# A change to a kernel

A Trainium2 kernel in raw Bass. Each change is traced through the code before it is run; then its result is given, and at the end why.

## The inputs

From the reference program:

~~~python
D_MODEL = 2048
BATCH = 1
SEQ = 256
DEPTH = 2
HEAD_DIM = 128
MIX_WIDTH = 2048
Q_BLOCK = 128
ROPE_THETA = 10000.0
EPS = 1e-6
MASKED = -1e30
FORCED = 1e9
NSA_HEADS = 8
NSA_KV_GROUPS = 2
NSA_CMP_LEN = 32
NSA_CMP_STRIDE = 16
NSA_CMP_HIDDEN = 256
NSA_SEL_LEN = 64
NSA_SEL_TOPN = 16
NSA_WINDOW = 512
DIFF_HEADS = 4
DIFF_QK_DIM = 64
DIFF_V_DIM = 128
DSA_HEADS = 12
DSA_KV_HEADS = 4
IDX_HEADS = 16
IDX_DIM = 64
DSA_TOPK_MAX = 256
MEM_HEADS = 4
MEM_LEN = 256
EVEN_SPLITS = (
    NSA_HEADS * HEAD_DIM,
    6 * NSA_KV_GROUPS * HEAD_DIM,
    NSA_HEADS * 3,
    NSA_HEADS * HEAD_DIM,
    DIFF_HEADS * 2 * DIFF_QK_DIM,
    DIFF_HEADS * 2 * DIFF_QK_DIM,
    DIFF_HEADS * DIFF_V_DIM,
    DIFF_HEADS * DIFF_V_DIM,
    MEM_HEADS * HEAD_DIM,
    MEM_HEADS * HEAD_DIM,
)
EVEN_IN = sum(EVEN_SPLITS)
ODD_IN = sum(ODD_SPLITS)
DEPTH_2 = 1
POOL_WIDTH = 1024
POOL_WINDOWS = (2, 4, 8, 16)
POOL_GROUPS = len(POOL_WINDOWS)
POOL_GROUP = POOL_WIDTH // POOL_GROUPS
def setup_inputs(seed=0):
    out = dict(first_inputs(seed))
    for name, value in second_inputs(seed + 1).items():
        if name != "x":
            out[name + "_2"] = value
    return out
def setup_inputs(seed=0):
    import zlib
    import numpy as np
    out = dict(_drawn_inputs(seed))
    spreads = {}
    factors = {'norm_gain': 3.049,
     'mem_norm_gain': 8.0,
     'mem_qk_gain': 8.0,
     'nsa_qk_gain': 8.0,
     'diff_qk_gain': 5.539,
     'diff_lambda': 7.103,
     'diff_subln_gain': 6.381,
     'dsa_qk_gain': 8.0,
     'g_mix_2': 4.806,
     'g_cross_2': 8.0,
     'g_mem_2': 8.0,
     'g_ffn_2': 64.0,
     'g_final_2': 7.839}
    for name, (base, spread) in spreads.items():
        noise = np.random.default_rng([zlib.crc32(name.encode()), seed]).standard_normal(out[name].shape)
        drawn = base * np.exp(spread * noise) if base else spread * noise
        out[name] = __import__('jax').numpy.asarray(drawn.astype(out[name].dtype))
    for name, factor in factors.items():
        out[name] = (out[name] * factor).astype(out[name].dtype)
    return out
~~~

## The kernel

This version passes the check below. Parts that the changes do not touch are left out, as marked.

~~~python
import math
from contextlib import ExitStack
import concourse.bass as bass
from concourse import mybir
import numpy as np
F32 = mybir.dt.float32
F32R = mybir.dt.float32r
BF16 = mybir.dt.bfloat16
I32 = mybir.dt.int32
U32 = mybir.dt.uint32
ALU = mybir.AluOpType
ACT = mybir.ActivationFunctionType
AX = mybir.AxisListType.X
P = 128
D = 2048
S = 256
NT = S // P
KC = D // P
# ... lines 19 to 23 left out
COLS = 512
STEP_A, STEP_CI = 432, 368
N_CMP, CMP_STRIDE, CMP_LEN, CMP_HID = 15, 16, 32, 256
# ... lines 27 to 68 left out
class Item:
    def __init__(self, src, shape):
        self.src, self.shape = src, shape
        self.size = int(np.prod(shape))
# ... lines 73 to 75 left out
def build_in(nc, A, out, ctx):
# ... lines 77 to 80 left out
    ps = ctx.enter_context(nc.psum_tensor("ps", [P, 8, 512], F32))
# ... lines 82 to 84 left out
    hT_hi, hT_lo = hT[:, :, 0], hT[:, :, 1]
    raw = sb("raw", [P, RAW, 2048])
    w_hi = sb("w_hi", [P, 2, 2048], F32R)
    w_lo = sb("w_lo", [P, 2, 2048], F32R)
# ... lines 89 to 109 left out
    lo_done = sem("lo_done")
    item_used = sem("item_used")
    evac_act = sem("evac_act")
    evac_dve = sem("evac_dve")
# ... lines 114 to 124 left out
    turn_dve = sem("turn_dve")
# ... lines 126 to 137 left out
    mem_in = sem("mem_in")
# ... lines 139 to 169 left out
    items = []
    evacs = [(0, 0)]
    class Gemm:
        def __init__(self, w, c0, c1, dst, step=COLS):
            self.step = step
            self.first = len(items) // 4
            self.dst = dst
            self.widths = []
            self.act0, self.dve0 = evacs[-1]
            self.adds = dst is None
            for c in range(c0, c1, step):
                n = min(step, c1 - c)
                self.widths.append(n)
                evacs.append((evacs[-1][0] + (not self.adds), evacs[-1][1] + 1))
# ... lines 184 to 189 stand in the diff
    MQT = [W(15616, 4, S), W(14496, 4, S)]
    MKV, MKV1 = W(4096, NT, 512), W(5120, NT, 512)
    MV1, MK1 = W(13568, NT, 512), W(14592, 4, S)
    B_PROJ = W(4096, NT, 2048)
# ... lines 194 to 201 left out
    IQT, IKZ = W(14496, 8, S), W(16544, 2, S)
    def part(name, k):
        return A[f"{name}.{k}"]
    g_memkv = [None, None]
    g_m = [None, None]
    g_out = [None, None]
    g_memkv[0] = Gemm(part("mem_w_kv", 0), 0, 1024, ("split2", MKV, MV[0]))
    g_memkv[1] = Gemm(part("mem_w_kv", 1), 0, 1024, ("split2", MKV1, MV1))
    g_m[0] = Gemm(part("even_w", EM), 0, EVEN_IN - EM, M_PROJ)
    g_b = Gemm(part("even_w", EB), 0, EM - EB, B_PROJ)
    g_a = Gemm(part("even_w", 0), 0, EA_Z, A_PROJ, STEP_A)
    g_az = Gemm(part("even_w", EA_Z), 0, EB - EA_Z, A_PROJ[:, :, EA_Z:EB])
    cmp_first = len(items) // 4
# ... lines 215 to 229 stand in the diff
    COUNT = W(16384, NT, S)
    XQT, XKT = W(8192, 4, S), W(9216, 4, S)
    g_xk = Gemm(part("w_ck_2", 0), 0, 512, XKV[:, :, 0:512])
    g_xv = Gemm(part("w_cv_2", 0), 0, 512, XKV[:, :, 512:1024])
    g_xq = Gemm(part("w_cq_2", 0), 0, 512, XQ)
    co_first = len(items) // 4
    co_dve0 = evacs[-1][1]
    evacs.append((evacs[-1][0], evacs[-1][1] + 4))
    for j in range(4):
        items.append(Item(A["w_co_2"][j], (4, 512)))
    pq_first = len(items) // 4
    pq_act0, pq_dve0 = evacs[-1]
    evacs.append((evacs[-1][0] + 4, evacs[-1][1] + 4))
    for g in range(4):
        for j in range(4):
            items.append(Item(A["w_pq_2"][g, j], (4, 512)))
    n_static = len(items)
    QTR = 32
    PARTS = E1 // QTR
    order = [("U", 0), ("U", 1)]
    for q in range(PARTS):
        order.append(("V", q))
        if q + 2 < PARTS:
            order.append(("U", q + 2))
# ... lines 254 to 257 left out
    turn_counts = [(0, 0)]
    class Turn:
        def __init__(self, blocks, split=False, dve_only=False):
            self.first, self.blocks, self.split = len(turn_counts) - 1, blocks, split
            for b, (_, outs) in enumerate(blocks):
                a, d = turn_counts[-1]
                n = len(outs)
                if split:
                    turn_counts.append((a + n, d + n))
                elif (self.first + b) % 2 == 0 and not dve_only:
                    turn_counts.append((a + n, d))
                else:
                    turn_counts.append((a, d + n))
    def head_turn(srcs, dst, scale=None):
        blocks = []
        for h in range(0, len(srcs), 2):
            n = min(2, len(srcs) - h)
            blocks.append(([srcs[h + i][:, t] for i in range(n) for t in range(NT)],
                           [(dst[:, h:h + n], (0, P), (0, n * S), scale)]))
        return Turn(blocks)
    def row_turn(src, gain, chunks=KC, at=0):
# ... lines 279 to 285 left out
    class Attention:
        def __init__(self, us, aside=False):
            self.aside = aside
            self.first, self.units = len(units), us
            units.extend(us)
            self.depth = 1 if aside else 2
            for n, u in enumerate(us, self.first):
                u["bank"], u["banks"] = (4 + n % 2, 2) if aside else ((4, 5, 2, 3)[n % 4], 4)
    PB = W(SCR, 2, 2, S)
    PTB = W(SCR + 1024, 2, 4, P)
# ... lines 296 to 308 left out
    plan = {}
# ... lines 310 to 417 left out
    PQT = W(0, KC, S)
# ... lines 419 to 446 left out
    def _(sp):
        for c, landing in ((0, mem_half), (D // 2, mem_in)):
            for t in range(NT):
                sp.dma_start(Y[:, t, c:c + D // 2], A["mem"][t * P:(t + 1) * P, c:c + D // 2]).then_inc(landing, 16)
        for n in range(n_static):
# ... lines 452 to 454 left out
            if n == 2:
                sp.wait_ge(mem_in, 32)
            if n >= RAW:
                sp.wait_ge(lo_done, n - RAW + 1)
            dst = raw[:, n % RAW, 0:it.size]
            sp.dma_start(dst, it.src).then_inc(landed[n % RAW], 16)
            if n == RAW - 1:
                for t in range(NT):
                    sp.dma_start(x[:, t], A["x"][0, t * P:(t + 1) * P]).then_inc(x_in, 16)
        uu = A["w_u_t"]
        vv = A["w_v_2"][0].rearrange("(r c) d -> c r d", c=E1)
        for n, (what, q) in enumerate(order):
            base, src = n_static + QTR * n, uu if what == "U" else vv
            if (what, q) == ("V", HALVED):
                for k in range(2):
                    with sp.Fori(0, HLOOPS) as i:
                        for s in range(RAW):
                            sp.wait_ge(lo_done, 4 * i + (base + 16 * k + s - RAW + 1))
                            rows = src[bass.ds(8 * i + (q * QTR + 2 * s), 2)][:, :, 1024 * (1 - k):1024 * (2 - k)]
# ... lines 474 to 476 left out
            with sp.Fori(0, QTR // RAW) as i:
                for s in range(RAW):
                    sp.wait_ge(lo_done, 4 * i + (base + s - RAW + 1))
# ... lines 480 to 489 left out
    class Steps:
        def __init__(self, eng, s):
            self.eng, self.s, self.n, self.phase = eng, s, 0, 0
            self.sq = 0
# ... lines 494 to 497 left out
        def meet(self):
            self.arrive()
            self.wait_all()
# ... lines 501 to 518 left out
        def rest(self, program):
            self.slot = 10 ** 6
            for _ in program:
                pass
    @block.tensor
    def _(pe):
        st = Steps(pe, None)
        turns = {}
        def turn_pair(name):
            if name not in turns:
                turns[name] = [turn_steps(plan[name]), 0]
            steps, pair = turns[name]
            if name == "mem0":
                pe.wait_ge(mem_half, 32)
                if pair >= 2:
                    pe.wait_ge(mem_in, 32)
            if name == "x0":
                pe.wait_ge(x_in, 32)
# ... lines 537 to 545 stand in the diff
            n_full = sum(w == g.step for w in g.widths)
            def group(i, q, width, turned=None, turning=None):
                par = (g.first + q) % 2
                for j in range(4):
                    if turned:
                        pe.wait_ge(turn_dve, turn_counts[plan[turned].first + 2 * j + 2][1])
                    pe.wait_ge(lo_done, 4 * i + (4 * g.first + j + 1))
                    n = 4 * g.first + j
                    for k in range(4):
                        c = 4 * j + k
                        for t in range(NT):
                            o = ps[:, 2 * par + t, 0:width]
                            hi, lo = hT_hi[:, c, t * P:(t + 1) * P], hT_lo[:, c, t * P:(t + 1) * P]
                            wh = w_hi[:, j % 2, k * width:(k + 1) * width]
                            wl = w_lo[:, j % 2, k * width:(k + 1) * width]
                            pe.matmul(o, hi, wh, start=(c == 0), stop=False)
                            pe.matmul(o, hi, wl, start=False, stop=False)
                            mm = pe.matmul(o, lo, wh, start=False, stop=(c == KC - 1))
                    mm.then_inc(item_used, 1)
                    if turned and j == 0:
                        turn_pair(turned)
                    if turning and j < 3:
                        turn_pair(turning)
                    if side is not None:
                        st.side(side, 4 * (g.first + i) + j)
            def emptied(i):
                if not isinstance(i, int) or g.dve0 + i - 1 > 0:
                    if not g.adds:
                        pe.wait_ge(evac_act, i + (g.act0 - 1))
                    pe.wait_ge(evac_dve, i + (g.dve0 - 1))
            pairs = n_full // 2 if n_full >= 4 and side is None and not turned and not turning else 0
            if pairs:
                first = 0
                if g.dve0 < 3:
                    first = 1
                    for i in range(2):
                        emptied(i)
                        group(i, i, g.step)
                with pe.Fori(first, pairs) as r:
                    for q in range(2):
                        emptied(2 * r + q)
                        group(2 * r + q, q, g.step)
# ... lines 588 to 593 stand in the diff
        def turn_steps(T):
            for b, (srcs, outs) in enumerate(T.blocks):
                n = T.first + b
                if n >= 4:
                    a, d = turn_counts[n - 3]
                    if a:
                        pe.wait_ge(turn_act, a)
                    if d:
                        pe.wait_ge(turn_dve, d)
                for i, s in enumerate(srcs):
                    rows, w = s.shape[0], s.shape[-1]
                    mm = pe.transpose(ps[0:w, 4 + n % 4, i * P:i * P + rows], s, ident[0:rows, 0:rows])
                mm.then_inc(turn_ready, 1)
                if b % 2 == 1:
                    yield
        def scores(n):
# ... lines 610 to 613 left out
            for i in range(2):
                o = ps[:, u["bank"], i * w:(i + 1) * w]
                if u["mask"] is not None:
                    pe.matmul(o, identb[:], u["mask"][:, u["tile"], 0:w], start=(i == 0), stop=False,
                              skip_group_check=True)
                    mm = pe.matmul(o, u["q"][i], u["k"][i][:, 0:w], start=False, stop=True, skip_group_check=True)
                else:
                    mm = pe.matmul(o, u["q"][i], u["k"][i][:, 0:w], start=(i == 0), stop=True,
                                   skip_group_check=True)
            mm.then_inc(s_ready, 1)
        reworked = [0]
        def attend(T):
            for _ in attend_steps(T):
                pass
        def attend_steps(T):
# ... lines 629 to 633 left out
            for r in range(N + 1):
# ... lines 635 to 637 left out
                if r < N:
# ... lines 639 to 648 left out
                    for i in range(len(u["v"])):
                        for c in range(u["nk"]):
                            mm = pe.transpose(ps[:, pt, m * P:(m + 1) * P],
                                              PB[:, n % 2, i, c * P:(c + 1) * P], ident[:])
                            m += 1
                    mm.then_inc(t_ready, 1)
                if r >= 1:
# ... lines 656 to 660 left out
                    for i in range(len(u["v"])):
                        o = ps[:, 7 if T.aside else n % 2, i * P:(i + 1) * P]
                        for c in range(u["nk"]):
                            mm = pe.matmul(o, PTB[:, n % 2, i * u["nk"] + c], u["v"][i](c),
                                           start=(c == 0), stop=(c == u["nk"] - 1))
                    mm.then_inc(o_ready, 1)
# ... lines 667 to 674 left out
        def cross_side():
            yield
            pe.wait_ge(evac_act, g_xk.act0 + 1)
            pe.wait_ge(evac_dve, g_xk.dve0 + 1)
# ... lines 679 to 690 left out
        def cmp_gemm():
            for j in range(2):
                for q in range(4):
                    n = 4 * cmp_first + 4 * j + q
                    pe.wait_ge(lo_done, n + 1)
                    for l in range(8):
                        o = ps[:, j, 0:CMP_HID]
                        a = j * 1024 + (8 * q + l) * 32
                        hi, lo = blk_hi[:, a:a + P], blk_lo[:, a:a + P]
                        wh = w_hi[:, n % 2, l * CMP_HID:(l + 1) * CMP_HID]
                        wl = w_lo[:, n % 2, l * CMP_HID:(l + 1) * CMP_HID]
# ... lines 702 to 704 left out
                        mm = pe.matmul(o, lo, wh, start=False, stop=last)
                    mm.then_inc(item_used, 1)
# ... lines 707 to 727 left out
        def index_side():
# ... lines 729 to 736 left out
            for v in range(16):
# ... lines 738 to 740 left out
                for i in range(2):
                    mm = pe.matmul(ps[:, 4 + v % 2, i * S:(i + 1) * S], IQT[:, b, t * P:(t + 1) * P], IKZ[:, i],
                                   start=(i == 0), stop=True, skip_group_check=True)
                mm.then_inc(rel_ready, 1)
# ... lines 745 to 752 left out
        for _ in range(3):
            turn_pair("mem0")
        gemm(g_memkv[0], turned="mem0")
        gemm(g_memkv[1], turning="x0")
        side = keys_side()
        st.begin(g_m[0])
        gemm(g_m[0], side, turned="x0")
# ... lines 760 to 808 left out
            for g in range(2):
                pe.matmul(ps[:, 2 * t + g, :], PCT[64 * g:64 * g + 64, t], VBD[64 * g:64 * g + 64, :],
                          start=True, stop=True)
        st.meet()
# ... lines 813 to 821 stand in the diff
        gemm(g_ci, side)
        gemm(g_c, side)
        gemm(g_cz, side)
        st.meet()
        st.rest(side)
        st.meet()
        turn(plan["cq"])
        turn(plan["ck"])
# ... lines 830 to 838 stand in the diff
        st.rest(side)
        st.meet()
        for g in range(4):
            for e in range(2):
# ... lines 843 to 845 left out
        st.meet()
        st.meet()
        turn(plan["dq"])
        turn(plan["dk"])
# ... lines 850 to 858 stand in the diff
        st.begin(g_xq)
        gemm(g_xq, side, turned="x3")
        st.rest(side)
        st.meet()
# ... lines 863 to 868 left out
        for j in range(4):
            n = 4 * co_first + j
            pe.wait_ge(lo_done, n + 1)
            for t in range(NT):
                o = ps[:, 2 * (j % 2) + t, :]
                if j >= 2 and t == 0:
                    pe.wait_ge(evac_dve, co_dve0 + j - 1)
                for k in range(4):
                    hi, lo = hT_hi[:, k, t * P:(t + 1) * P], hT_lo[:, k, t * P:(t + 1) * P]
                    wh, wl = w_hi[:, n % 2, k * 512:(k + 1) * 512], w_lo[:, n % 2, k * 512:(k + 1) * 512]
                    pe.matmul(o, hi, wh, start=(k == 0), stop=False)
                    pe.matmul(o, hi, wl, start=False, stop=False)
                    mm = pe.matmul(o, lo, wh, start=False, stop=(k == 3))
            mm.then_inc(item_used, 1)
# ... lines 883 to 887 left out
        def key_scores(g):
            pe.wait_ge(evac_act, pq_act0 + g + 1)
            pe.wait_ge(evac_dve, pq_dve0 + g + 1)
# ... lines 891 to 893 left out
            for t in range(NT):
                for i in range(4):
                    c = 4 * g + i
                    mm = pe.matmul(ps[:, 4 + (2 * g + t) % 4, i * P:(i + 1) * P], PQT[:, c, t * P:(t + 1) * P],
                                   SKT[:, c % 2], start=True, stop=True)
                mm.then_inc(key_ready, 1)
        for g in range(4):
            if g >= 2:
                pe.wait_ge(evac_act, pq_act0 + g - 1)
                pe.wait_ge(evac_dve, pq_dve0 + g - 1)
            for j in range(4):
                n = 4 * (pq_first + g) + j
                pe.wait_ge(lo_done, n + 1)
                for k in range(4):
                    for c in range(4):
# ... lines 909 to 917 left out
                        mm = pe.matmul(o, w_lo[:, n % 2, a:a + P], hT_hi[:, kc], start=False, stop=last,
                                       skip_group_check=True)
                mm.then_inc(item_used, 1)
# ... lines 921 to 924 left out
        def activations(i, s, q):
            pe.wait_ge(lo_done, 4 * i + (u_first[q] + s + 1))
            if q > 0:
                pe.wait_ge(sums_done, 4 * i + ((q - 1) * QTR + s + 1))
                for k in range(KC):
                    wh, wl = w_hi[:, s % 2, k * P:(k + 1) * P], w_lo[:, s % 2, k * P:(k + 1) * P]
                    pe.matmul(ps[:, s % 2, :], wh, hT[:, k].rearrange("p n t -> p (n t)"), start=(k == 0), stop=False,
                              skip_group_check=True)
                    mm = pe.matmul(ps[:, s % 2, 0:S], wl, hT_hi[:, k], start=False, stop=(k == KC - 1),
                                   skip_group_check=True)
                mm.then_inc(item_used, 1)
# ... lines 936 to 938 left out
            for k in range(KC):
                wh, wl = w_hi[:, s % 2, k * P:(k + 1) * P], w_lo[:, s % 2, k * P:(k + 1) * P]
                pe.matmul(o, wh, hT_hi[:, k], start=(k == 0), stop=False)
                pe.matmul(o, wh, hT_lo[:, k], start=False, stop=False)
                mm = pe.matmul(o, wl, hT_hi[:, k], start=False, stop=(k == KC - 1))
            mm.then_inc(item_used, 1)
        def dense(i, s, g, bank=2):
# ... lines 946 to 950 left out
            for k in range(TG):
                o = ps[:, bank + b, k * QTR:(k + 1) * QTR]
                for n in range(3):
                    mm = pe.matmul(o, hot_r[:, b, k], hot_g[:, b, n, k], start=n == 0, stop=n == 2)
            mm.then_inc(gate_ready, 1)
        def outputs(i, s, q, first, last):
            pe.wait_ge(lo_done, 4 * i + (v_first[q] + s + 1))
            pe.wait_ge(c_lo_done, 4 * i + (c_first[q] + s + 1))
            fresh = range(8) if q == 0 else range(4) if q <= HALVED else (2, 3)
            for b in range(8):
# ... lines 961 to 963 left out
                wh, wl = w_hi[:, s % 2, n * 512:(n + 1) * 512], w_lo[:, s % 2, n * 512:(n + 1) * 512]
                pe.matmul(o, ch, wh, start=first and b in fresh, stop=False, skip_group_check=True)
                pe.matmul(o, ch, wl, start=False, stop=False, skip_group_check=True)
                mm = pe.matmul(o, cl, wh, start=False,
                               stop=last and (q == PARTS - 1 or b < 4), skip_group_check=True)
                if last and b < 7:
                    mm.then_inc(bank_done, 1)
            mm.then_inc(item_used, 1)
        def half_outputs(i, s, k, first=False):
            pe.wait_ge(lo_done, 4 * i + (v_first[HALVED] + 16 * k + s + 1))
            for j in range(2):
# ... lines 975 to 979 left out
                for t in (1, 0):
                    if first and k == 1 and j + t == 0:
                        pe.wait_ge(gate_used, STEPS * (PARTS - 1) + 16 + 2)
                    for m in range(2):
# ... lines 984 to 986 left out
                        wh, wl = w_hi[:, s % 2, a:a + 512], w_lo[:, s % 2, a:a + 512]
                        pe.matmul(o, ch, wh, start=first and j == 0 and t == 0, stop=False, skip_group_check=True)
                        pe.matmul(o, ch, wl, start=False, stop=False, skip_group_check=True)
                        mm = pe.matmul(o, cl, wh, start=False, stop=False, skip_group_check=True)
                mm.then_inc(item_used if j else c_used, 1)
# ... lines 992 to 1055 left out
    def _(act):
        st = Steps(act, act_step)
# ... lines 1058 to 1065 left out
        def split(q, s, size):
            if not isinstance(q, int) or 4 * q + s >= 2:
                act.wait_ge(item_used, 4 * q + (s - 1))
            act.wait_ge(landed[s], 16 * q + 16)
            act.activation(w_hi[:, s % 2, 0:size], raw[:, s, 0:size], ACT.Copy).then_inc(hi_done, 1)
        deferred = []
        def settle():
            if deferred:
                n = deferred.pop() + 2
                split(n // 4, n % 4, items[n].size if n < n_static else 2048)
        def ahead(n, last=False):
            settle()
            if last:
                deferred.append(n)
                return
            n += 2
            split(n // 4, n % 4, items[n].size if n < n_static else 2048)
        turns = {}
        def turn_pair(name):
            if name not in turns:
                turns[name] = turn_steps(plan[name])
            next(turns[name])
        def gemm(g, side=None, turned=None, turning=None, rows=None):
            def evac(i):
                if g.adds:
                    return
                act.wait_ge(item_used, 4 * (g.first + i) + 4)
                par, w = (g.first + i) % 2, g.widths[i]
                dst = g.dst[1 + i][:, 0, 0:w] if isinstance(g.dst, tuple) else g.dst[:, 0, i * g.step:i * g.step + w]
                act.wait_ge(norm_r, norms[0])
                act.activation(dst, ps[:, 2 * par, 0:w], ACT.Copy, scale=sm(NR)).then_inc(evac_act, 1)
            for i in range(len(g.widths)):
                for j in range(4):
                    ahead(4 * (g.first + i) + j, i == len(g.widths) - 1 and j == 3)
                    if turned and i + j == 0:
                        turn_pair(turned)
                    if rows is not None:
                        norm_part(rows, 4 * i + j, len(g.widths) == 1)
                    if j == 1 and i > 0:
                        evac(i - 1)
                    if i == len(g.widths) - 1 and j == 3:
                        evac(i)
# ... lines 1108 to 1113 stand in the diff
                    act.activation(Y[:, t], rows[:, t], ACT.Square, accum_out=sm(NSUM + t)).then_inc(norm_sum, 1)
                    norms[0] += t
            if slot == (2 if short else 4):
                act.wait_ge(norm_var, norms[0])
                act.activation(sm(NSD, 2), sm(NSUM, 2), ACT.Sqrt).then_inc(norm_sd, 1)
        def turn(T):
            for _ in turn_steps(T):
                pass
        def turn_steps(T):
            for b, (srcs, outs) in enumerate(T.blocks):
                n = T.first + b
                if T.split:
                    act.wait_ge(turn_ready, n + 1)
                    for hi, lo, (c0, c1), gain in outs:
                        act.activation(hi, ps[:, 4 + n % 4, c0:c1], ACT.Copy,
# ... lines 1129 to 1138 left out
        def attend(T):
            for _ in attend_steps(T):
# ... lines 1141 to 1166 left out
        def factors(rows):
            for t in range(NT):
                act.activation(Y[:, t], rows[:, t], ACT.Square, accum_out=sm(NSUM + t)).then_inc(norm_sum, 1)
# ... lines 1170 to 1172 left out
        def squares(jobs):
            for j, (src, n, dh, *_, where) in enumerate(jobs):
                if sqs[0]:
                    act.wait_ge(sq_free, sqs[0])
                rows = src.shape[0]
# ... lines 1178 to 1205 left out
        def keys_side():
            act.wait_ge(evac_dve, g_memkv[1].dve0 + 2)
# ... lines 1208 to 1219 left out
        def memory_side(l):
            loaded()
            act.wait_ge(evac_dve, g_m[l].dve0 + 2)
# ... lines 1223 to 1297 left out
        act.dma_start(W(SCR, NT, S), A["causal"]).then_inc(const_in, 16)
        act.dma_start(W(SCR + 1024, P), A["ident"]).then_inc(const_in, 16)
# ... lines 1300 to 1305 left out
        gemm(g_memkv[0], turned="mem0", rows=Y)
        gemm(g_memkv[1], turning="x0")
        side = keys_side()
        st.begin(g_m[0])
        gemm(g_m[0], side, turned="x0", rows=x)
# ... lines 1311 to 1325 left out
        gain_rows([(j, A["nsa_qk_gain"][0, j]) for j in range(4)])
        load(PET, A["pe_t"])
        load(W2, A["cmp_w2"])
        load(ROPE_C, A["rope_cmp"])
        load(VIS, A["cmp_vis"])
        load(ROPE_A, A["rope128"])
# ... lines 1332 to 1340 left out
        for n in range(4 * cmp_first, 4 * cmp_first + 8):
            ahead(n, n == 4 * cmp_first + 7)
# ... lines 1343 to 1365 left out
        st.meet()
        turn(plan["pc"])
        st.meet()
        st.meet()
# ... lines 1370 to 1382 stand in the diff
        gemm(g_ci, side)
        gemm(g_c, side)
        gemm(g_cz, side)
        st.meet()
        st.rest(side)
        silu(C_PROJ[:, :, 3664:5200])
        st.meet()
        turn(plan["cq"])
        turn(plan["ck"])
# ... lines 1392 to 1406 stand in the diff
        st.rest(side)
        st.meet()
        st.meet()
        for c in range(8):
            act.activation(hT_hi[:, c], ps[:, c // 2, (c % 2) * S:(c % 2 + 1) * S], ACT.Copy,
                           scale=sm(176 + c)).then_inc(mix_hi, 1)
        st.meet()
        turn(plan["dq"])
        turn(plan["dk"])
# ... lines 1416 to 1426 stand in the diff
        st.begin(g_xq)
        gemm(g_xq, side, turned="x3", rows=x)
        st.rest(side)
        st.meet()
# ... lines 1431 to 1436 left out
        load(IOTA, A["iota"])
        for j in range(2):
            load(SKN[:, j], A["sub_keys"][j])
        for j in range(4):
            ahead(4 * co_first + j, j == 3)
# ... lines 1442 to 1445 left out
        act.activation(Y[:, 0], x[:, 0], ACT.Copy, scale=sm(NR))
# ... lines 1447 to 1450 left out
        def pq_evac(g):
            act.wait_ge(item_used, 4 * (pq_first + g) + 4)
# ... lines 1453 to 1458 left out
        for g in range(4):
            for j in range(4):
                ahead(4 * (pq_first + g) + j, g == 3 and j == 3)
# ... lines 1462 to 1469 left out
        def activate(i, s, q):
# ... lines 1471 to 1475 left out
            act.wait_ge(item_used, 4 * i + (u_first[q] + s + 1))
# ... lines 1477 to 1488 left out
        def high(i, s, q):
            if not isinstance(i, int) or 4 * i + s >= 2 or q > HALVED and s == 1:
                act.wait_ge(item_used, 4 * i + (v_first[q] + s - 1))
# ... lines 1492 to 1504 left out
        def half_high(i, s, k, j):
            if j == 0:
                act.wait_ge(c_used, 4 * i + (16 * k + s))
            elif not isinstance(i, int) or 16 * k + 4 * i + s > 0:
                act.wait_ge(item_used, 4 * i + (v_first[HALVED] + 16 * k + s))
# ... lines 1510 to 1518 left out
        for q in range(PARTS):
# ... lines 1520 to 1537 left out
            if q > HALVED:
                split(v_first[q] // 4, 1, 2048)
                act.dma_start(GFIN, A["g_final_2"].partition_broadcast(P)).then_inc(fin_in, 16)
# ... lines 1541 to 1569 left out
    def _(pool):
# ... lines 1571 to 1577 left out
    def _(dve):
        st = Steps(dve, dve_step)
# ... lines 1580 to 1583 left out
        def split(q, s, size):
            dve.wait_ge(hi_done, 4 * q + (s + 1))
            dve.tensor_tensor(w_lo[:, s % 2, 0:size], raw[:, s, 0:size], w_hi[:, s % 2, 0:size].bitcast(F32),
                              ALU.subtract).then_inc(lo_done, 1)
        deferred = []
        def settle():
            if deferred:
                n = deferred.pop() + 2
                split(n // 4, n % 4, items[n].size if n < n_static else 2048)
        def ahead(n, last=False):
            settle()
            if last:
                deferred.append(n)
                return
            n += 2
            split(n // 4, n % 4, items[n].size if n < n_static else 2048)
        turns = {}
        def turn_pair(name):
            if name not in turns:
                turns[name] = turn_steps(plan[name])
            next(turns[name])
        def gemm(g, side=None, turned=None, turning=None, normed=False):
            def evac(i):
                dve.wait_ge(item_used, 4 * (g.first + i) + 4)
                par, w = (g.first + i) % 2, g.widths[i]
                if g.adds:
                    for t in range(NT):
                        xs = x[:, t, i * g.step:i * g.step + w]
                        e = dve.tensor_tensor(xs, xs, ps[:, 2 * par + t, 0:w], ALU.add)
                else:
                    dst = g.dst[1 + i][:, 1, 0:w] if isinstance(g.dst, tuple) else g.dst[:, 1, i * g.step:i * g.step + w]
                    e = dve.tensor_scalar(dst, ps[:, 2 * par + 1, 0:w], sm(NR + 1), None, ALU.mult)
                e.then_inc(evac_dve, 1)
            for i in range(len(g.widths)):
                for j in range(4):
                    ahead(4 * (g.first + i) + j, i == len(g.widths) - 1 and j == 3)
                    if turned and i + j == 0:
                        turn_pair(turned)
                    if normed:
                        norm_part(4 * i + j, len(g.widths) == 1)
                    if j == 1 and i > 0:
                        evac(i - 1)
                    if i == len(g.widths) - 1 and j == 3:
                        evac(i)
# ... lines 1628 to 1633 stand in the diff
                dve.wait_ge(norm_sum, 2 * norms[0])
                dve.tensor_scalar(sm(NSUM, 2), sm(NSUM, 2), 1.0 / D, EPS, ALU.mult, ALU.add).then_inc(norm_var, 1)
            if slot == (2 if short else 4):
                dve.wait_ge(norm_sd, norms[0])
                dve.reciprocal(sm(NR, 2), sm(NSD, 2)).then_inc(norm_r, 1)
                dve.wait_ge(norm_r, norms[0])
        def turn(T):
            for _ in turn_steps(T):
                pass
        def turn_steps(T):
            for b, (srcs, outs) in enumerate(T.blocks):
                n = T.first + b
                if T.split:
                    for m, (hi, lo, (c0, c1), gain) in enumerate(outs):
                        dve.wait_ge(turn_act, turn_counts[n + 1][0])
                        src = ps[:, 4 + n % 4, c0:c1]
                        if gain is None:
                            dve.tensor_tensor(lo, src, hi.bitcast(F32), ALU.subtract).then_inc(turn_dve, 1)
                        else:
                            dve.scalar_tensor_tensor(out=lo, in0=src, scalar=gain, in1=hi.bitcast(F32),
                                                     op0=ALU.mult, op1=ALU.subtract).then_inc(turn_dve, 1)
                elif n % 2 == 1:
                    dve.wait_ge(turn_ready, n + 1)
                    for dst, (r0, r1), (c0, c1), scale in outs:
# ... lines 1658 to 1660 left out
                        if scale:
                            dve.tensor_scalar(dst, src, scale, None, ALU.mult).then_inc(turn_dve, 1)
                        else:
                            dve.tensor_copy(dst, src).then_inc(turn_dve, 1)
                if b % 2 == 1:
                    yield
        def attend(T):
            for _ in attend_steps(T):
                pass
        def attend_steps(T):
            N = len(T.units)
            lag = 2 if T.aside else 3
            for r in range(N + lag):
# ... lines 1674 to 1677 left out
                    dve.tensor_reduce(sm(NEG + 2 * (n % 4), 2), hv(ps[:, units[n]["bank"], 0:2 * w], 2), AX, ALU.max,
                                      negate=True).then_inc(m_ready, 1)
                if 1 <= r <= N:
# ... lines 1681 to 1684 left out
                    if u["kind"] == "dilated":
# ... lines 1686 to 1688 left out
                        dve.tensor_reduce(sm(RSUM + c, 2), pb, AX, ALU.add).then_inc(a_ready, 1)
# ... lines 1690 to 1692 left out
                    if u["kind"] == "diff":
# ... lines 1694 to 1696 left out
                        dve.scalar_tensor_tensor(out=p0, in0=p1, scalar=sm(RINV + c + 1), in1=p0,
                                                 op0=ALU.mult, op1=ALU.add).then_inc(a_ready, 1)
# ... lines 1699 to 1723 left out
        def factors():
            norms[0] += 1
            dve.wait_ge(norm_sum, 2 * norms[0])
            dve.tensor_scalar(sm(NSUM, 2), sm(NSUM, 2), 1.0 / D, EPS, ALU.mult, ALU.add).then_inc(norm_var, 1)
# ... lines 1728 to 1753 left out
        def qk_steps(jobs, mid, rope_table, at=None):
            off = 0
            offs = []
            for src, n, dh, g, scale, rope, where in jobs:
                sqs[0] += 1
                dve.wait_ge(sq_ready, sqs[0])
                rows = src.shape[0]
                dve.tensor_reduce(small[0:rows, SS + off:SS + off + n], hv(W(SQ, n * dh)[0:rows], n), AX,
                                  ALU.add).then_inc(sq_free, 1)
# ... lines 1763 to 1767 left out
            for (src, n, dh, *_), o in zip(jobs, offs):
                rows = src.shape[0]
# ... lines 1770 to 1782 left out
            for (src, n, dh, g, scale, rope, where), o in zip(jobs, offs):
                rows = src.shape[0]
# ... lines 1785 to 1845 left out
        def rotate_part(c0):
            for t in range(NT):
# ... lines 1848 to 1850 left out
                x1, x2 = v[:, :, 0:16], v[:, :, 16:32]
# ... lines 1852 to 1959 left out
        gemm(g_memkv[0], turned="mem0", normed=True)
# ... lines 1961 to 1963 left out
        gemm(g_memkv[1], turning="x0")
        side = keys_side()
        st.begin(g_m[0])
        gemm(g_m[0], side, turned="x0", normed=True)
# ... lines 1968 to 2012 left out
        for n in range(4 * cmp_first, 4 * cmp_first + 8):
            ahead(n, n == 4 * cmp_first + 7)
# ... lines 2015 to 2035 left out
        done(dve.tensor_scalar(VB, VIS, -1.0, -MASKED, ALU.add, ALU.mult))
        for t in range(NT):
# ... lines 2038 to 2042 left out
            done(dve.tensor_tensor(pc, pc, bh8(VB[:, t, 0:N_CMP]), ALU.add))
# ... lines 2044 to 2047 left out
        for t in range(NT):
            pc = PC[:, t].rearrange("p (h c) -> p h c", h=8)
            done(dve.tensor_tensor(pc, pc, VIS[:, t].unsqueeze(1).broadcast_to([P, 8, 16]), ALU.mult))
            done(dve.tensor_reduce(MX[:, t], pc, AX, ALU.add))
# ... lines 2052 to 2058 left out
        for t in range(NT):
            for g in range(2):
                gt = GATE[:, t, 12 * g:12 * g + 12].rearrange("p (r k) -> p r k", k=3)[:, :, 0]
                dve.tensor_tensor(hv(Y[:, t, g * 512:(g + 1) * 512], 4), hv(ps[:, 2 * t + g, :], 4),
                                  gt.unsqueeze(2).broadcast_to([P, 4, P]), ALU.mult)
        st.meet()
# ... lines 2065 to 2073 stand in the diff
        gemm(g_ci, side)
        gemm(g_c, side)
        gemm(g_cz, side)
        st.meet()
        st.rest(side)
        st.meet()
        turn(plan["cq"])
        turn(plan["ck"])
        st.meet()
# ... lines 2083 to 2091 stand in the diff
        st.rest(side)
        st.meet()
        st.meet()
        for c in range(8):
            dve.wait_ge(mix_hi, c - c % 2 + 2)
            dve.scalar_tensor_tensor(out=hT_lo[:, c], in0=ps[:, c // 2, (c % 2) * S:(c % 2 + 1) * S],
                                     scalar=sm(176 + c), in1=hT_hi[:, c].bitcast(F32), op0=ALU.mult,
                                     op1=ALU.subtract)
        st.meet()
        turn(plan["dq"])
        turn(plan["dk"])
# ... lines 2103 to 2111 stand in the diff
        st.begin(g_xq)
        gemm(g_xq, side, turned="x3", normed=True)
        st.rest(side)
        st.meet()
# ... lines 2116 to 2121 left out
        for j in range(4):
            ahead(4 * co_first + j, j == 3)
            dve.wait_ge(item_used, 4 * co_first + j + 1)
            for t in range(NT):
                xs = x[:, t, j * 512:(j + 1) * 512]
                e = dve.tensor_tensor(xs, xs, ps[:, 2 * (j % 2) + t, :], ALU.add)
            e.then_inc(evac_dve, 1)
        st.meet()
        factors()
        dve.tensor_scalar(Y[:, 1], x[:, 1], sm(NR + 1), None, ALU.mult)
# ... lines 2132 to 2135 left out
        def pq_evac(g):
            dve.wait_ge(item_used, 4 * (pq_first + g) + 4)
            dve.tensor_copy(PQT[:, 4 * g + 2:4 * g + 4], ps[:, 2 * (g % 2) + 1, :].rearrange("p (a t) -> p a t", a=2)
                            ).then_inc(evac_dve, 1)
# ... lines 2140 to 2219 left out
        for _ in choosing:
# ... lines 2221 to 2245 left out
        def weigh(i, s, g, bank=2):
# ... lines 2247 to 2250 left out
        def add_halves(i, s, q):
            dve.wait_ge(item_used, 4 * i + (u_first[q] + s + 1))
            dve.tensor_reduce(CTS[q % 2][:, bass.ds(4 * i + s, 1)].rearrange("p a t -> p (a t)"),
                              ps[:, s % 2, :].rearrange("p (n t) -> p t n", n=2), AX, ALU.add).then_inc(sums_done, 1)
# ... lines 2255 to 2285 left out
        def half_step(i, s, k, end=False):
# ... lines 2287 to 2289 left out
            if k == 1 and isinstance(i, int) and i + s == 0:
                for b in (2, 3):
                    xs = x[:, 0, b * 512:(b + 1) * 512]
                    dve.wait_ge(item_used, v_first[HALVED] + 16)
                    dve.tensor_tensor(xs, xs, ps[:, b, :], ALU.add).then_inc(flushed, 1)
# ... lines 2295 to 2305 left out
        for q in range(PARTS):
# ... lines 2307 to 2339 left out
            def bank_ends(b):
                if b < 7:
                    dve.wait_ge(bank_done, 7 * (q - (q > HALVED)) + b + 1)
                else:
                    dve.wait_ge(item_used, v_first[q] + QTR)
                xs = x[:, b // 4, (b % 4) * 512:(b % 4 + 1) * 512]
# ... lines 2346 to 2352 left out
        def variance(t):
            dve.wait_ge(fin_sum, 4 * t + 4)
            done(dve.tensor_reduce(sm(136 + t), sm(128 + 4 * t, 4), AX, ALU.add))
            dve.tensor_scalar(sm(136 + t), sm(136 + t), 1.0 / D, EPS, ALU.mult, ALU.add).then_inc(fin_var, 1)
# ... lines 2357 to 2376 left out
def kernel(**inputs):
# ... lines 2378 to 2381 left out
    rows = [a.pop("mem_norm_gain")[None], a.pop("norm_gain")] + [
# ... lines 2383 to 2390 left out
    def cut(w, step=COLS):
        rows, width = w.shape
# ... lines 2393 to 2424 left out
~~~

## The check

Each version is built for the chip and then run in the instruction-level simulator with its race detector on. The run must end, and the outputs must be finite and agree with the reference within bounds. A version can fail by a data race, a semaphore race, a deadlock, NaN or inf, wrong values, a read of memory that it has not written, or a refusal by the build. The simulator fills memory that was never written with NaN and refuses most reads of bytes that still belong to an earlier tile.

## Change 1, to the kernel above

~~~diff
--- before.py
+++ after.py
@@ -184,6 +184,15 @@
                 for j in range(4):
                     at = 4 * KC // 4 * P * c + j * P * 4 * n
                     items.append(Item(w[at:at + P * 4 * n].rearrange("(p x) -> p x", p=P), (4, n)))
+    class OutGemm:
+        def __init__(self, w):
+            self.first = len(items) // 4
+            self.dve0 = evacs[-1][1]
+            for j in range(4):
+                for c in range(4):
+                    at = 4 * KC // 4 * P * COLS * c + j * P * 4 * COLS
+                    items.append(Item(w[at:at + P * 4 * COLS].rearrange("(p x) -> p x", p=P), (4, COLS)))
+            evacs.append((evacs[-1][0], evacs[-1][1] + 16))
     Y = W(0, NT, D)
     M_PROJ = Y[:, :, 0:1024]
     MK, MV = [W(11520, 4, S), W(15520, 4, S)], [W(12544, NT, 512), W(16544, NT, 512)]
@@ -215,15 +224,15 @@
     for j in range(2):
         for q in range(4):
             items.append(Item(A["cmp_w1"][j, q], (8, CMP_HID)))
-    g_out[0] = Gemm(part("w_out", 0), 0, D, None)
+    g_out[0] = OutGemm(part("w_out", 0))
     g_m[1] = Gemm(part("odd_w", OM), 0, ODD_IN - OM, M_PROJ)
     g_ci = Gemm(part("odd_w", OI), 0, OZ - OI, C_PROJ[:, :, OI:OZ], STEP_CI)
     g_c = Gemm(part("odd_w", 0), 0, OI, C_PROJ)
     g_cz = Gemm(part("odd_w", OZ), 0, OM - OZ, C_PROJ[:, :, OZ:OM])
-    g_out[1] = Gemm(part("w_out", 1), 0, D, None)
+    g_out[1] = OutGemm(part("w_out", 1))
     D_PROJ = W(4096, NT, 4096)
     g_in2 = Gemm(part("w_in_2", 0), 0, 4096, D_PROJ)
-    g_out2 = Gemm(part("w_out_2", 0), 0, D, None)
+    g_out2 = OutGemm(part("w_out_2", 0))
     XKV = W(4096, NT, 1024)
     XQ = W(6144, NT, 512)
     MIXT, WPOOL, POOLM = W(12288, 8, S), W(14336, 8, S), W(16384, 8, S)
@@ -537,9 +546,9 @@
             if name == "mem2":
                 pe.wait_ge(mem_in, 64)
             if name in ("x1", "x2"):
-                pe.wait_ge(evac_dve, g_out[name == "x2"].dve0 + pair + 1)
+                pe.wait_ge(evac_dve, g_out[name == "x2"].dve0 + 12 + pair + 1)
             if name == "x3":
-                pe.wait_ge(evac_dve, g_out2.dve0 + 4)
+                pe.wait_ge(evac_dve, g_out2.dve0 + 16)
             next(steps)
             turns[name][1] += 1
         def gemm(g, side=None, turned=None, turning=None):
@@ -588,6 +597,29 @@
             for i in range(2 * pairs, len(g.widths)):
                 emptied(i)
                 group(i, i, g.widths[i], turned if i == 0 else None, turning if i == len(g.widths) - 1 else None)
+        def out_gemm(g, rows, first, turning):
+            for _ in range(2):
+                turn_pair(rows)
+            for m in range(16):
+                j, c = m // 4, m % 4
+                n = 4 * g.first + m
+                pe.wait_ge(evac_dve, g.dve0 + m - 1)
+                if j >= first:
+                    pe.wait_ge(turn_dve, turn_counts[plan[rows].first + 2 * (j - first) + 2][1])
+                pe.wait_ge(lo_done, n + 1)
+                for k in range(4):
+                    for t in range(NT):
+                        o = ps[:, 2 * ((g.first + m) % 2) + t, :]
+                        hi, lo = hT_hi[:, 4 * j + k, t * P:(t + 1) * P], hT_lo[:, 4 * j + k, t * P:(t + 1) * P]
+                        wh, wl = w_hi[:, n % 2, k * COLS:(k + 1) * COLS], w_lo[:, n % 2, k * COLS:(k + 1) * COLS]
+                        pe.matmul(o, hi, wh, start=(k == 0), stop=False)
+                        pe.matmul(o, hi, wl, start=False, stop=False)
+                        mm = pe.matmul(o, lo, wh, start=False, stop=(k == 3))
+                mm.then_inc(item_used, 1)
+                if m < 2 and first == 0:
+                    turn_pair(rows)
+                if m > 12:
+                    turn_pair(turning)
         def turn(T):
             for _ in turn_steps(T):
                 pass
@@ -813,9 +845,7 @@
         st.meet()
         attend(plan["as"])
         st.meet()
-        turn(plan["y0"])
-        st.meet()
-        gemm(g_out[0], turning="x1")
+        out_gemm(g_out[0], "y0", 0, "x1")
         gemm(g_m[1], turned="x1")
         side = index_side()
         st.begin(g_ci)
@@ -830,9 +860,7 @@
         st.meet()
         attend(plan["ac"])
         st.meet()
-        turn(plan["y1"])
-        st.meet()
-        gemm(g_out[1], turning="x2")
+        out_gemm(g_out[1], "y1", 0, "x2")
         side = pool_side()
         st.begin(g_in2)
         gemm(g_in2, side, turned="x2")
@@ -850,9 +878,7 @@
         st.meet()
         attend(plan["ad"])
         st.meet()
-        turn(plan["y2"])
-        st.meet()
-        gemm(g_out2, turning="mem2")
+        out_gemm(g_out2, "y2", 2, "mem2")
         gemm(g_xk, turned="mem2")
         gemm(g_xv, turning="x3")
         side = cross_side()
@@ -1108,6 +1134,18 @@
                     if turning and i == len(g.widths) - 1 and j < 3:
                         turn_pair(turning)
                     st.side(side, 4 * (g.first + i) + j)
+        def out_gemm(g, rows, first, turning):
+            for _ in range(2):
+                turn_pair(rows)
+            for m in range(16):
+                ahead(4 * g.first + m, m == 15)
+                if m < 2 and first == 0:
+                    turn_pair(rows)
+                if m == 0 and turning == "mem2":
+                    for t in range(NT):
+                        act.dma_start(Y[:, t], A["mem_2"][t * P:(t + 1) * P]).then_inc(mem_in, 16)
+                if m > 12:
+                    turn_pair(turning)
         def norm_part(rows, slot, short):
             for t in range(NT):
                 if slot == (0 if short else 1 + t):
@@ -1370,13 +1408,11 @@
         st.meet()
         attend(plan["as"])
         st.meet()
-        turn(plan["y0"])
         load(MK[1], mk_kept)
         load(MV[1], mv_kept)
-        st.meet()
         gain_rows([(3, A["mem_qk_gain"][1, 0]), (0, A["dsa_qk_gain"][0, 0]), (1, A["dsa_qk_gain"][0, 1])])
         load(ROPE64_IN, A["rope64"])
-        gemm(g_out[0], turning="x1")
+        out_gemm(g_out[0], "y0", 0, "x1")
         gemm(g_m[1], turned="x1", rows=x)
         side = index_side()
         st.begin(g_ci)
@@ -1392,15 +1428,13 @@
         st.meet()
         attend(plan["ac"])
         st.meet()
-        turn(plan["y1"])
-        st.meet()
         load(WPOOL.rearrange("p (g c) e -> p g c e", g=4), A["w_pool_2"][0].rearrange("g (c p) e -> p g c e", p=P))
         load(POOLM, A["pool"].rearrange("p s g t -> p (s g) t"))
         load(sm(176, 8), A["pool_scale_2"])
         act.dma_start(posi[:], A["positions_2"]).then_inc(late_in, 16)
         late[0] += 16
         load(inv2[:], A["inv2"])
-        gemm(g_out[1], turning="x2")
+        out_gemm(g_out[1], "y1", 0, "x2")
         side = pool_side()
         st.begin(g_in2)
         gemm(g_in2, side, turned="x2", rows=x)
@@ -1416,11 +1450,7 @@
         st.meet()
         attend(plan["ad"])
         st.meet()
-        turn(plan["y2"])
-        st.meet()
-        for t in range(NT):
-            act.dma_start(Y[:, t], A["mem_2"][t * P:(t + 1) * P]).then_inc(mem_in, 16)
-        gemm(g_out2, turning="mem2")
+        out_gemm(g_out2, "y2", 2, "mem2")
         gemm(g_xk, turned="mem2", rows=Y)
         gemm(g_xv, turning="x3")
         side = cross_side()
@@ -1628,6 +1658,25 @@
                     if turning and i == len(g.widths) - 1 and j < 3:
                         turn_pair(turning)
                     st.side(side, 4 * (g.first + i) + j)
+        def out_gemm(g, rows, first, turning):
+            def evac(m):
+                dve.wait_ge(item_used, 4 * g.first + m + 1)
+                for t in range(NT):
+                    xs = x[:, t, (m % 4) * COLS:(m % 4 + 1) * COLS]
+                    e = dve.tensor_tensor(xs, xs, ps[:, 2 * ((g.first + m) % 2) + t, :], ALU.add)
+                e.then_inc(evac_dve, 1)
+            for _ in range(2):
+                turn_pair(rows)
+            for m in range(16):
+                ahead(4 * g.first + m, m == 15)
+                if m > 0:
+                    evac(m - 1)
+                if m == 15:
+                    evac(m)
+                if m < 2 and first == 0:
+                    turn_pair(rows)
+                if m > 12:
+                    turn_pair(turning)
         def norm_part(slot, short):
             if slot == (1 if short else 3):
                 norms[0] += 1
@@ -2065,9 +2114,7 @@
         attend(plan["as"])
         gate_by(Y[:, :, 0:1024], A_PROJ[:, :, 2584:3608])
         st.meet()
-        turn(plan["y0"])
-        st.meet()
-        gemm(g_out[0], turning="x1")
+        out_gemm(g_out[0], "y0", 0, "x1")
         gemm(g_m[1], turned="x1", normed=True)
         side = index_side()
         st.begin(g_ci)
@@ -2083,9 +2130,7 @@
         attend(plan["ac"])
         gate_by(Y[:, :, 0:1536], C_PROJ[:, :, 3664:5200])
         st.meet()
-        turn(plan["y1"])
-        st.meet()
-        gemm(g_out[1], turning="x2")
+        out_gemm(g_out[1], "y1", 0, "x2")
         side = pool_side()
         st.begin(g_in2)
         gemm(g_in2, side, turned="x2", normed=True)
@@ -2103,9 +2148,7 @@
         st.meet()
         attend(plan["ad"])
         st.meet()
-        turn(plan["y2"])
-        st.meet()
-        gemm(g_out2, turning="mem2")
+        out_gemm(g_out2, "y2", 2, "mem2")
         gemm(g_xk, turned="mem2", normed=True)
         gemm(g_xv, turning="x3")
         side = cross_side()
~~~

### Trace

1. Hunks in order.
 - `OutGemm`: 16 items queued j-major instead of column-major; `evacs` grows by 16 DVE counts and 0 ACT counts.
 - `g_out[0]`, `g_out[1]`, `g_out2` become `OutGemm`.
 - PE `turn_pair`: thresholds for x1/x2 become `dve0 + 12 + pair + 1`, for x3 `dve0 + 16`.
 - PE `out_gemm`: y turns (banks 4-7) interleaved with 16 single-item groups in banks 0-3.
 - PE call sites: turn and one meet removed at y0, y1, y2.
 - ACT `out_gemm`: splits, turn halves, the `mem_2` DMA into Y.
 - ACT call sites: three meets removed; loads now precede the y turns.
 - DVE `out_gemm`: splits, `x +=` evacuation per item, turn halves. Call sites: three meets removed.

2. Does each item fetch the right weights? `Gemm` uses `4 * KC // 4 * P * c + j * P * 4 * n` with c a column start, so for n = 512 block c' starts at 2048·512·c'. `OutGemm` uses `4 * KC // 4 * P * COLS * c + j * P * 4 * COLS`, which is the same number. Item m = 4j + c holds rows of quarter j and columns of block c. PE reads `hT_hi[:, 4 * j + k]` and DVE adds to columns `(m % 4) * COLS`. Both agree. The item count stays 16, so `first` of every later Gemm is unchanged.

3. Is the PSUM ping-pong safe? Item m writes banks `2 * ((g.first + m) % 2) + t` after `pe.wait_ge(evac_dve, g.dve0 + m - 1)`. At m=2 that is dve0+1, so evac(0) of the same banks is finished. At m=9 it is dve0+8, evac(7). At m=15 it is dve0+14, evac(13). At m=0 and 1 the earlier users of banks 0-3 (attention scores and outputs) lie before the retained meet after `attend`. The next Gemm's group 0 uses the parity of m=14 and waits `dve0 - 1`, which is the old dve0+15, evac(14). Group 1 waits for evac(15). Each bank gets `start=(k == 0)` per item and `stop=(k == 3)`; the two t outputs sit in different banks, so one start does not clear the other's written-bits.

4. New same-engine dependence: evac(m+4) reads x columns that evac(m) wrote, on DVE. The Trainium skill warns that program order on that engine does not make a read after write safe. Is there a semaphore? evac(4) waits `item_used >= 4*first + 5`, raised by PE item 4. PE issued item 4 only after `evac_dve >= dve0 + 3`, so evac(2), and evac(0) before it, had completed. At m=15, item 15 follows evac(13), past evac(11). The chain through PE orders every such pair. The increment sits on the t=1 add; with DVE's strict FIFO datapath the t=0 add precedes it, and four evacuations separate the pair.

5. y0 and y1 pairs. The 16 chunks make four pairs: two before the loop, one after m=0, one after m=1. PE waits `turn_counts[plan[rows].first + 2 * (j - first) + 2]`: for j=0 blocks 0-1, for j=3 (m=12) blocks 6-7. All four have been issued by m=1. Transposes n reuse bank 4+n%4 after `turn_counts[n - 3]`, so block 4 waits for block 0 on both engines. hT chunks 8-15 are written while items 0-2 read chunks 0-3, which are disjoint.

6. y2 with first=2: j=0,1 take hT chunks 0-7, written from banks 0-3 by the `mix_hi` code and followed by a meet. The constants imply two pairs into chunks 8-15; `row_turn`'s body and the plan line are left out. Both pairs precede the loop and j=2, j=3 wait for blocks up to first+2 and first+4.

7. Do the three streams interlock in the first trips? The splits of items 0 and 1 come from the preceding `ahead` calls and `settle()` at m=0. ACT and DVE run pairs 0 and 1; PE transposes both first. PE item 0 needs only item 0's split. ACT then splits item 1, waits for item 0 to be used before splitting item 2, and takes pair 2, which PE transposes after item 0. DVE's m=1 does `ahead`, evac(0), pair 3; PE transposes pair 3 after item 1, with no wait on evac(0) until m=2. No cycle.

8. Last trips. At m=13 PE finishes item 13, then x1 pair 0 waits dve0+13, evac(12). DVE at m=13 splits item 15 (item 13 used), does evac(12), then enters pair 0. At m=14, evac(13) precedes pair 1, threshold dve0+14. At m=15 DVE does evac(14), evac(15), then pair 2; PE's threshold is dve0+15. Pair 3 comes in the next Gemm at j=0, threshold dve0+16. Every wait has an earlier provider.

9. Does x1 overwrite hT still in use? Pair 0 at m=13 writes chunks 0-3, pair 1 writes 4-7, pair 2 writes 8-11; items 12-15 read only 12-15. Writers wait `turn_ready`, raised by transposes behind earlier matmuls, and the Trainium skill states that matmuls complete in program order. Pair p reads x columns 512p to 512p+511, last written by evac(12+p). x is complete there.

10. ACT's `norm_part` squares x at slots 1 and 2 of the next Gemm. Its ordering runs through pair 3: PE waited dve0+16, and ACT waited that pair's `turn_ready` at i+j=0. The x3 threshold dve0+16 likewise covers all of g_out2.

11. The removed meet before the `mem_2` DMA: can Y be overwritten under y2's transposes? ACT has already run both y2 pairs, each block with `act.wait_ge(turn_ready, n + 1)`, so the reads of Y are done before the DMA is issued at m=0. DVE's Y work precedes the meet after `attend`. mem2 transposes wait `mem_in >= 64`.

12. Loads moved ahead of y0 and y1: MK[1], MV[1], WPOOL and POOLM start at 14336 or above, clear of Y (0 to 4096) and not hT. `ROPE64_IN`'s definition is left out, but the old order loaded it before full-row squares into Y in g_m[1] and it is named for later rope use, so it should not lie there. `gain_rows`' body is not printed either; its previous readers lie before the kept meet.

13. Meet counts: one removed at each of three sites on PE, ACT and DVE, so the counts stay matched. Code outside the print that reads `g_out` attributes cannot be checked.

14. No step yields a fault. The riskiest new access is the repeated read-modify-write of x in `evac`, closed by `pe.wait_ge(evac_dve, g.dve0 + m - 1)` together with DVE's `item_used` wait. The sum is fp32 in four parts, a rounding difference only. The forecast is a pass.

Verdict before the run: it passes the check (chance of passing: 86 in 100).

### Result

The version passed the check.

## Why change 1 passed

A near version failed with a data race:

~~~text
PsumBankConflict: PSUM bank conflict (core 0): DVE READ(ps) and the earlier PE WRITE(ps) both use PSUM bank 2, partitions 0-31, and nothing orders them: the earlier instruction is PE instruction #4743 and engine DVE is only synchronized with PE instructions through #4726.
Prior Instruction I-6395 :  PE Matmult out=[dt.float32@ps_set+1024:[[4096, 128], [1, 512]]] in=[dt.float32r@w_hi_set+512:[[4096, 128], [1, 512]], dt.float32r@hT_set+768:[[8192, 128], [1, 128]]] start_tensor_calc=False stop_tensor_calc=False tile_size=(128, 128) tile_position=(0, 0) 
[cut]
~~~

From that version to this one:

~~~diff
--- before.py
+++ after.py
@@ -610,5 +610,5 @@
                 for k in range(4):
                     for t in range(NT):
-                        o = ps[:, 2 * (m % 2) + t, :]
+                        o = ps[:, 2 * ((g.first + m) % 2) + t, :]
                         hi, lo = hT_hi[:, 4 * j + k, t * P:(t + 1) * P], hT_lo[:, 4 * j + k, t * P:(t + 1) * P]
                         wh, wl = w_hi[:, n % 2, k * COLS:(k + 1) * COLS], w_lo[:, n % 2, k * COLS:(k + 1) * COLS]
@@ -1664,5 +1664,5 @@
                 for t in range(NT):
                     xs = x[:, t, (m % 4) * COLS:(m % 4 + 1) * COLS]
-                    e = dve.tensor_tensor(xs, xs, ps[:, 2 * (m % 2) + t, :], ALU.add)
+                    e = dve.tensor_tensor(xs, xs, ps[:, 2 * ((g.first + m) % 2) + t, :], ALU.add)
                 e.then_inc(evac_dve, 1)
             for _ in range(2):
~~~

The weakest place is the handover from item 15 of an `OutGemm` to the next `Gemm`. Its group 0 writes banks by `par = (g.first + q) % 2` and waits `pe.wait_ge(evac_dve, i + (g.dve0 - 1))`. At i = 0 that is the `OutGemm`'s dve0 + 15, so evac(0) to evac(14) are done and evac(15) may still be reading.

An `OutGemm` advances `first` by 4, so group 0 has the parity of `g.first`. With `2 * ((g.first + m) % 2) + t`, item 15 lies in the other pair of banks, and group 0 reuses item 14's.

The near version used `2 * (m % 2) + t`. Item 15 is then always in banks 2 and 3; where `g.first` is odd, group 0 writes them during evac(15). Its message fits: a PE write of bank 2, a DVE read, no order. The operands `w_hi_set+512` and `hT_set+768` give an even-numbered item, k = 1, chunk 1. In the near `out_gemm` an even item writes banks 0 and 1, so the write is likely the next `Gemm`'s j = 0.

The rule comes from the message and the Trainium skill's PSUM page: two engines may not use one bank and quadrant at once. The page says the chip does not arbitrate.

The trace in hindsight. The forecast was right. Step 3 decided it: group 0 "uses the parity of m=14" and waits for evac(14), exactly the property whose absence made the near version fail. It did not show that `first` grows by 4, which that needs.

Step 4: "four evacuations separate the pair" is false: three lie between evac(m) and evac(m+4). The semaphore chain given there still holds.

Steps 5 and 6 rest on `row_turn`'s left-out body, and step 12 guesses at `ROPE64_IN` and `gain_rows`. The pass settles those doubts for the simulator only.

To carry over. When a loop with its own PSUM bank alternation replaces one that shared a running parity, check that the last item's bank differs from the one the next loop writes first, given the exact count that loop waits for.
